# A change to a kernel

A Trainium2 kernel in Tile. Each change is traced through the code before it is run; then its result is given, and at the end why.

## The inputs

From the reference program:

~~~python
D_MODEL = 1024
BATCH = 1
SEQ = 1024
DEPTH = 1
DEC_BATCH = 8
DEC_SEQ = 1
PAST_LEN = 1024
PAGE_SIZE = 128
N_MEM = 256
NSA_HEADS = 8
NSA_KV_HEADS = 2
NSA_GROUP = NSA_HEADS // NSA_KV_HEADS
HEAD_DIM = 64
CMP_BLOCK = 32
CMP_STRIDE = 16
SEL_BLOCK = 64
SEL_TOP = 16
WINDOW = 512
Q_BLOCK = 128
N_KV_SLOTS = 4
FORCE_BONUS = 1e4
GLA_HEADS = 4
GLA_DK = 64
GLA_DV = 128
GLA_GATE_RANK = 16
GLA_GATE_TAU = 16.0
GLA_CHUNK = 64
X_HEADS = 4
X_HEAD_DIM = 128
N_BUCKETS = 32
MAX_DISTANCE = 128
D_FF = 2816
CONV_W = 3
N_BRANCH = 3
EPS = 1e-6
NEG_INF = -1e30
TINY = 1e-30
NSA_QW = NSA_HEADS * HEAD_DIM
NSA_KVW = 6 * NSA_KV_HEADS * HEAD_DIM
NSA_GW = 3 * NSA_HEADS
GLA_KW = GLA_HEADS * GLA_DK
GLA_VW = GLA_HEADS * GLA_DV
X_W = X_HEADS * X_HEAD_DIM
IN_SIZES = (NSA_QW, NSA_KVW, NSA_GW, GLA_KW, GLA_KW, GLA_VW, GLA_GATE_RANK, GLA_VW, X_W, N_BRANCH * D_MODEL)
D_IN = sum(IN_SIZES)
kernel_name = 'nsa_gla_memory_hybrid_step'
~~~

The reference program's inputs, by name, type and shape:

~~~text
x_prompt: float32 [1, 1024, 1024]
x_sample: float32 [8, 1, 1024]
cache_kv: float32 [80, 128, 4, 2, 64]
cache_win: float32 [8, 512, 2, 2, 64]
state_gla: float32 [8, 4, 64, 128]
state_conv: float32 [8, 2, 2816]
cache_mem: float32 [8, 256, 2, 4, 128]
page_table: int32 [8, 8]
mem_prompt: float32 [1, 256, 1024]
g_mix: float32 [1024]
w_in: float32 [1024, 6440]
g_nsa_q: float32 [64]
g_nsa_k: float32 [3, 64]
cmp_k_pe: float32 [32, 64]
cmp_k_w1: float32 [32, 64, 64]
cmp_k_w2: float32 [64, 64]
cmp_v_pe: float32 [32, 64]
cmp_v_w1: float32 [32, 64, 64]
cmp_v_w2: float32 [64, 64]
rel_bias: float32 [32, 8]
w_gla_gate: float32 [16, 256]
b_gla_gate: float32 [256]
g_gla_o: float32 [128]
g_mem: float32 [1024]
w_mem_kv: float32 [1024, 1024]
g_x_q: float32 [128]
g_x_k: float32 [128]
w_nsa_out: float32 [512, 1024]
w_gla_out: float32 [512, 1024]
w_x_out: float32 [512, 1024]
w_o: float32 [1024, 1024]
g_ffn: float32 [1024]
w_up: float32 [1024, 5632]
conv_w: float32 [3, 2816]
conv_b: float32 [2816]
w_down: float32 [2816, 1024]
~~~

## The kernel

This version passes the check below. Parts that the changes do not touch are left out, as marked.

~~~python
from contextlib import ExitStack
import numpy as np
import concourse.bass as bass
import concourse.tile as tile
from concourse import mybir
FT = mybir.dt.float32
FR = mybir.dt.float32r
I32 = mybir.dt.int32
AF = mybir.ActivationFunctionType
OP = mybir.AluOpType
AX = mybir.AxisListType
PSUM = bass.MemoryType.PSUM
DRAM = bass.MemoryType.DRAM
P = 128
D = 1024
S = 1024
NB = 8
# ... lines 18 to 31 stand in the diff
FT_N = FF // P
XS = 128 ** -0.5
C_Q, C_KV, C_G, C_GQ, C_GK, C_GV, C_LR, C_R, C_XQ, C_M = (
    0, 512, 1280, 1304, 1560, 1816, 2328, 2344, 2856, 3368)
SW = 1602
W_SEL, W_WIN, W_CMP = 0, 1025, 1538
def _bucket(rel):
    n = np.maximum(rel, 0)
    nf = np.maximum(n, 1).astype(np.float32)
    large = 16 + (np.log(nf / np.float32(16)) / np.float32(np.log(8.0)) * np.float32(16)).astype(np.int32)
    return np.where(n < 16, n, np.minimum(large, 31))
def _onehot(rel, ok):
    rel = np.asarray(rel).reshape(-1)
    ok = np.broadcast_to(np.asarray(ok).reshape(-1), rel.shape)
    m = np.zeros((33, rel.size), np.float32)
    m[np.where(ok, _bucket(rel), 32), np.arange(rel.size)] = 1.0
    return m
def _const_tables():
    f = {}
    p = np.arange(P)
    f["id"] = np.eye(P)
    f["mhalf"] = np.full((P, 64), -0.5)
    f["edge"] = np.where(p[None, :] > p[:, None], 0.0, NEG)
    f["glam"] = (p[:, None] <= p[None, :])
    f["gm"] = (p[:, None] // 4 == p[None, :] // 4)
    f["ohb"] = np.zeros((P, P))
# ... lines 58 to 61 left out
    f["xd"] = np.broadcast_to(np.eye(NB, 32).reshape(1, -1), (P, NB * 32))
    f["m2"] = np.stack([(p % 32) // 8 == 0, (p % 32) // 8 == 1], 1)
    f["hm"] = (p[:, None] % 8 == np.arange(8)[None, :])
    j = np.arange(17)
    f["blk"] = np.broadcast_to(j, (P, 17))
    f["forced"] = np.broadcast_to(np.where((j == 0) | (j >= 15), 1e4, 0.0), (P, 17))
    c = np.arange(P)
    ov = (c[:, None] * 16 < j[None, :] * 64 + 64) & (c[:, None] * 16 + 32 > j[None, :] * 64)
    f["ovl"] = ov & (c < 63)[:, None]
    f["s4"] = (p[:, None] % 32 == np.arange(32)[None, :])
    f["vc"] = (p >= 31)[:, None]
    f["mod8"] = (p % 8)[:, None]
    f["one"] = np.ones((P, 1))
    off, cols = {}, 0
    for k, a in f.items():
        off[k] = (cols, a.shape[1])
        cols += a.shape[1]
    big = np.concatenate([np.asarray(a, np.float32) for a in f.values()], 1)
    jj, cc = np.meshgrid(np.arange(16), np.arange(64), indexing="ij")
    sel = _onehot(1024 - (16 * cc + jj), True)
    j8, c8 = np.meshgrid(np.arange(8), np.arange(64), indexing="ij")
    wi = 8 * c8 + j8
    win = _onehot(512 - wi, wi > 0)
    cmp_ = _onehot(993 - 16 * np.arange(64), np.arange(64) < 63)
    new = _onehot(np.zeros(1, np.int64), True)
    dec = np.concatenate([sel, new, win, new, cmp_], 1)
    assert dec.shape[1] == SW
    p0, k = np.meshgrid(np.arange(16), np.arange(127), indexing="ij")
    rel = p0 + 977 - 16 * k
    cx = _onehot(rel, rel >= 0)
    rel = 255 - np.arange(383)
    near = _onehot(rel, rel >= 0)
    far = _onehot(np.full(1, 200), True)
    assert (_bucket(np.arange(113, 2000)) == 31).all()
    oh = np.concatenate([dec, cx, near, far], 1)
    return big, off, oh
_BIG, _OFF, _OH = _const_tables()
O_CX, O_NEAR, O_FAR = SW, SW + 2032, SW + 2032 + 383
N_OH = _OH.shape[1]
# ... lines 101 to 122 stand in the diff
    wp = ctx.enter_context(pool("wp"))
    dp = ctx.enter_context(tc.tile_pool(name="dp", bufs=1, space=DRAM))
    pd = ctx.enter_context(tc.tile_pool(name="pd", bufs=2, space=PSUM))
    pt = ctx.enter_context(tc.tile_pool(name="pt", bufs=2, space=PSUM))
    ps = ctx.enter_context(tc.tile_pool(name="ps", bufs=3, space=PSUM))
    po = ctx.enter_context(tc.tile_pool(name="po", bufs=1, space=PSUM))
    def bank_d():
        return pd.tile([P, 512], FT, name="bd")
    def bank_t():
        return pt.tile([P, 512], FT, name="bt")
# ... lines 133 to 136 left out
    cb = cp.tile([P, _BIG.shape[1]], FT, name="cb")
# ... lines 138 to 142 left out
    def tr(out, in_):
        k, m = in_.shape
        if m > 64:
            PE.transpose(out, in_, ident[:k, :k])
        else:
            PE.matmul(out, in_, ident[:k, :k], start=True, stop=True)
# ... lines 149 to 155 left out
    def pcopy(out, in_):
        G.tensor_scalar(out, in_, 1.0, 0.0, op0=OP.mult, op1=OP.add)
    def rstd_of(pl, ss, n, dim):
        v = pl.tile([P, n], FT, name=f"rv{n}", bufs=2)
        r = pl.tile([P, n], FT, name=f"rr{n}", bufs=2)
        k = ss.shape[0]
        V.tensor_scalar(v[:k], ss, 1.0 / dim, EPS, op0=OP.mult, op1=OP.add)
        G.tensor_tensor(r[:k], v[:k], C("mhalf")[:k, :n], op=OP.pow)
# ... lines 164 to 166 left out
        V.tensor_tensor(lo, src, hi.bitcast(FT), op=OP.subtract)
    def weights(kt, fill):
        raw = wp.tile([P, 1024], FT, name="wraw", bufs=3)
        hi = wp.tile([P, 1024], FR, name="whi", bufs=2)
        lo = wp.tile([P, 1024], FR, name="wlo", bufs=2)
        fill(raw.rearrange("p (k m) -> p k m", m=P)[:, :kt])
# ... lines 173 to 175 left out
    def mm3(out, w, ah, al, kt):
        n, last = 0, 3 * kt - 1
        for k in range(kt):
            for a, b in ((w[0], ah), (w[0], al), (w[1], ah)):
                PE.matmul(out, a[:, k], b(k), start=n == 0, stop=n == last)
                n += 1
    def dense(kt, fill, ah, al, evac, chunks=(0, 1, 2), bank=None):
        w = weights(kt, fill)
# ... lines 184 to 189 left out
    def dense_cm(jobs, ah, al):
        ws = [weights(8, fill) for fill, _ in jobs]
        for c, (c0, c1) in enumerate(CHS):
            for w, (_, evac) in zip(ws, jobs):
# ... lines 194 to 199 left out
    def bcast(pl, name, ap, n):
        t = pl.tile([P, n], FT, name=name)
        SY.dma_start(t, bass.AP(tensor=ap.tensor, offset=ap.offset, ap=[[0, P], [1, n]]))
        return t
    def norm_block(pl, xt, k, gb, hi, lo, t0):
# ... lines 205 to 210 left out
        for h in range(2):
# ... lines 212 to 215 left out
            split(hi[:, 4 * h:4 * h + 4, t0:t0 + k], lo[:, 4 * h:4 * h + 4, t0:t0 + k], bv)
# ... lines 217 to 244 left out
    o_win = A["win_p"].rearrange("b t s k d -> (b t) (s k d)")
    o_win_s = A["win_s"].rearrange("b t s k d -> b t (s k d)")
    o_mem = A["mem_kv_p"].rearrange("b (i p) s h d -> (b i) p (s h d)", p=P)
    w_in = A["w_in"].rearrange("(k p) m -> p k m", p=P)
    hctx = ExitStack()
    hp = hctx.enter_context(pool("hp"))
    h_hi = hp.tile([P, 8, NT], FR, name="h_hi")
    h_lo = hp.tile([P, 8, NT], FR, name="h_lo")
    w1 = hp.tile([P, 2, 8, 2, 64], FT, name="w1")
    w2 = hp.tile([64, 2, 64], FT, name="w2")
    hh = lambda k: h_hi[:, k]
    hl = lambda k: h_lo[:, k]
    def fill_steps():
        def raw_copy(scale=1.0):
            return lambda o, b: SC.activation(o, b, AF.Copy, scale=scale)
        def silu2(o, b):
            SC.activation(o, b, AF.Tanh, scale=0.5)
            V.scalar_tensor_tensor(o, o, 1.0, b, op0=OP.add, op1=OP.mult)
        jobs = []
        row = 0
        for c0, n, fn in ((C_XQ, 4, raw_copy()), (C_GQ, 2, raw_copy(0.125)), (C_GK, 2, raw_copy()),
                          (C_GV, 4, raw_copy()), (C_R, 4, silu2)):
            for i in range(n):
                jobs.append((c0 + i * P, d_z, row, fn))
                row += 1
        for i in [br * 8 + m for br in (2, 1, 0) for m in range(8)]:
            jobs.append((C_M + i * P, d_g, i, lambda o, x: SC.activation(o, x, AF.Tanh, scale=0.5)))
        ws = weights(8, colfill(A["w_in"], jobs[0][0]))
        for n, (c0, dst, row, fn) in enumerate(jobs):
            w = ws
            for c, (t0, t1) in enumerate(CHS):
# ... lines 276 to 294 stand in the diff
    with pool("xp") as xp:
        gmix = bcast(xp, "gmix", A["g_mix"], D)
        for i in range(9):
            xt = xp.tile([P, D], FT, name="xt", bufs=3)
            k = P if i < 8 else NB
            SY.dma_start(xt[:k], xsrc[i] if i < 8 else xdec)
            norm_block(xp, xt, k, gmix, h_hi, h_lo, i * P)
    SY.dma_start(cb[:, 192:], A["big"][:, 192:])
    SY.dma_start(gqb, bass.AP(tensor=A["g_nsa_q"].tensor, offset=0, ap=[[0, P], [1, 64]]))
    V.tensor_scalar(gqb, gqb, 0.125, None, op0=OP.mult)
    SY.dma_start(gkb, bass.AP(tensor=A["g_nsa_k"].tensor, offset=0, ap=[[0, P], [64, 3], [1, 64]]))
    SY.dma_start(bfar, bass.AP(tensor=A["rel_bias"].tensor, offset=31 * 8, ap=[[0, P], [1, 8]]))
    with pool("bt") as bt_:
# ... lines 308 to 314 left out
        for c0 in range(0, n, 512):
            w = min(512, n - c0)
            b = bank_s()
            PE.matmul(b[:8, :w], rb, oh[:, c0:c0 + w], start=True, stop=True)
# ... lines 319 to 321 left out
    def cmp_weights(pl):
        pn = pl.tile([32, P], FT, name="pen")
        for s, nm in enumerate("kv"):
            src = A[f"cmp_{nm}_w1"]
            for r in range(2):
                SY.dma_start(w1[:, s, :, r], bass.AP(tensor=src.tensor, offset=r * 65536,
# ... lines 328 to 331 left out
        V.tensor_scalar(w2, w2, 0.5, None, op0=OP.mult)
# ... lines 333 to 337 left out
        for s in range(2):
            for r in range(2):
                for jp in range(8):
                    PE.matmul(b[:1, s * 64:(s + 1) * 64], pe[:, s * 16 + r * 8 + jp:s * 16 + r * 8 + jp + 1], w1[:, s, jp, r],
# ... lines 342 to 348 left out
    def mem_kv():
        with pool("xa") as xa:
            gxk = bcast(xa, "gxk", A["g_x_k"], P)
            gmem = bcast(xa, "gmem", A["g_mem"], D)
            mt_hi = xa.tile([P, 8, 256], FR, name="mt_hi")
            mt_lo = xa.tile([P, 8, 256], FR, name="mt_lo")
# ... lines 355 to 360 left out
            for half in range(2):
                mb = [bank_s(), bank_s()]
                for kk in range(4):
                    raw = wp.tile([P, 1024], FT, name="wraw", bufs=3)
                    hi = wp.tile([P, 1024], FR, name="whi", bufs=2)
                    lo = wp.tile([P, 1024], FR, name="wlo", bufs=2)
# ... lines 367 to 369 left out
                    for i in range(2):
                        for k2 in range(2):
                            k = 2 * kk + k2
                            for x, (aa, ww) in enumerate(((mt_hi, hi), (mt_lo, hi), (mt_hi, lo))):
                                PE.matmul(mb[i], aa[:, k, i * P:(i + 1) * P], ww[:, k2 * 512:(k2 + 1) * 512],
# ... lines 375 to 388 left out
    for i in range(2, 6):
        fill, evac = kvjob(i)
        dense(8, fill, hh, hl, evac)
# ... lines 392 to 394 left out
        def qfill(raw, g=g):
            for kv in range(2):
                h = kv * 4 + g
                SY.dma_start(raw[:, :, kv * 64:kv * 64 + 64], w_in[:, :, h * 64:h * 64 + 64])
        dense(8, qfill, hh, hl, lambda c, cs, b, g=g: SC.activation(qT[g][:, cs], b, AF.Copy))
    smT = ap_.tile([P, NT], FT, name="smT")
    def small(raw):
        V.memset(raw, 0.0)
        SY.dma_start(raw[:, :, 0:24], w_in[:, :, C_G:C_G + 24])
# ... lines 404 to 415 stand in the diff
            tr(dst, kvT[s][:, ts])
        sq = atx.tile([P, 256], FT, name="ksq", bufs=2)
        SC.activation(sq[:k, :128], b1[:k, 256:384], AF.Square)
        SC.activation(sq[:k, 128:], b2[:k, :128], AF.Square)
        ss = atx.tile([P, 4], FT, name="kss", bufs=2)
        V.tensor_reduce(ss[:k], sq[:k].rearrange("p (a d) -> p a d", d=64), axis=AX.X, op=OP.add)
        r = rstd_of(atx, ss[:k], 4, 64)
        row = atx.tile([P, 768], FT, name="krow", bufs=3)
        SC.activation(row[:k, :256], b1[:k, :256], AF.Copy)
# ... lines 425 to 446 left out
        for a in range(8):
            V.scalar_tensor_tensor(qn[:k, a * 64:a * 64 + 64], bq[:k, a * 64:a * 64 + 64], r[:k, a:a + 1],
                                   gqb[:k], op0=OP.mult, op1=OP.mult)
        SY.dma_start(d_q[ts] if i < 8 else d_dec[:, 768:], qn[:k])
        bg = bank_t()
        PE.matmul(bg[:k, :24], smT[:24, ts], ident[:24, :24], start=True, stop=True)
        gsrc = bg[:k, :24].rearrange("p (h x) -> p h x", x=3)
        gdst = gates[:k, i].rearrange("p (h x) -> p h x", x=3)
        SC.activation(gdst[:, :, 0:2], gsrc[:, :, 1:3], AF.Tanh, scale=0.5)
# ... lines 456 to 463 stand in the diff
        for s in range(2):
            for kv in range(2):
                xT = pl.tile([P, 8, P], FT, name="xT", bufs=2)
                for jh in range(2):
                    Xs = X(s, kv, jh)
                    b = bank_t()
                    bvw = b[:, :4 * k].rearrange("p (a c) -> p a c", c=k)
                    for a in range(4):
                        tr(bvw[:, a], Xs[:k, a * P:(a + 1) * P])
                    copy(xT[:, 4 * jh:4 * jh + 4, :k], bvw)
                for jp in range(8):
                    PE.matmul(hv[:, 2 * s + kv], w1[:, s, jp].rearrange("p r e -> p (r e)"), xT[:, jp, :k],
# ... lines 476 to 485 left out
        V.tensor_scalar(ux, ux, 0.044715, 1.0, op0=OP.mult, op1=OP.add)
        V.tensor_tensor(ux, ux, hx, op=OP.mult)
        SC.activation(ux, ux, AF.Tanh, scale=0.7978845608028654)
        V.scalar_tensor_tensor(hx, ux, 1.0, hx, op0=OP.add, op1=OP.mult)
        ob = bank_s()
        for s in range(2):
            for kv in range(2):
                o = (2 * s + kv) * 64
                PE.matmul(ob[:k, o:o + 64], hid[:, 2 * s + kv, :k], w2[:, s], start=True, stop=True)
# ... lines 495 to 500 left out
    def nsa():
# ... lines 502 to 504 left out
        kcT = n0.tile([P, 2, 64], FR, name="kcT")
        kT = n0.tile([P, 2, 2, S], FR, name="kT")
# ... lines 507 to 510 left out
        with pool("nk") as nk_:
            for i in range(8):
# ... lines 513 to 515 left out
                ks = nk_.tile([P, 4, 2, 64], FR, name="ks", bufs=2)
# ... lines 517 to 524 left out
            SY.dma_start(nb_, bass.AP(tensor=d_near.tensor, offset=d_near.offset + 127,
                                      ap=[[382, P], [P * 383, 8], [1, 256]]))
            for h in range(8):
                SY.dma_start(cbi[:, h], bass.AP(tensor=d_cx.tensor, offset=d_cx.offset + h * 8 * 2032 + 7,
# ... lines 529 to 540 left out
            kcs = nk_.tile([64, 2, 2, 64], FR, name="kcs")
# ... lines 542 to 544 left out
                tr(b[:, kv * 64:kv * 64 + 64], kcs[:, kv].rearrange("p a d -> p (a d)").bitcast(FT))
            SC.activation(kcT.rearrange("p a c -> p (a c)"), b[:, :128], AF.Copy)
        npl = nctx.enter_context(pool("np"))
        ring = npl.ring(28 * 1024 + 512, name="pring")
        prev = None
        for qb in range(8):
            for gp in range(2):
                qn = npl.tile([P, 4, 2, 64], FT, name="aq", bufs=2)
                for dup in range(2):
                    SY.dma_start(qn[:, :, dup], d_q[qb * P:(qb + 1) * P, gp * 256:(gp + 1) * 256].rearrange(
# ... lines 555 to 568 stand in the diff
    def nsa_group(npl, ring, qn, qb, gp, kT, kcT, vS, vc2, nb_, cbi, ebi):
        qt = npl.tile([P, 2, 4, P], FR, name="qt", bufs=2)
        b = bank_t()
        for i in range(4):
            tr(b[:, i * P:(i + 1) * P], qn[:, i].rearrange("p u d -> p (u d)"))
        split(qt[:, 0], qt[:, 1], b.rearrange("p (i t) -> p i t", t=P))
        mx = npl.tile([P, 4, 3], FT, name="mx", bufs=3)
        nm = npl.tile([P, 4, 3], FT, name="nm", bufs=3)
        sm = npl.tile([P, 4, 3], FT, name="sm", bufs=3)
        rs = npl.tile([P, 4, 3], FT, name="rs", bufs=3)
# ... lines 579 to 587 left out
        def scores(i, ops):
            used, bank, seen = 512, None, {}
            cnt = {br: sum(1 for x in ops if x[0] == br) for br, *_ in ops}
            for br, kap, dst, bias in ops:
                w = dst.shape[-1]
# ... lines 593 to 596 left out
                for x in range(2):
                    PE.matmul(sp, qt[:, x, i], kap, start=x == 0, stop=x == 1)
                seen[br] = seen.get(br, 0) + 1
# ... lines 600 to 613 left out
        def rescale(t, i, br):
            G.tensor_scalar(t, t, rs[:, i, br:br + 1], 1.0, op0=OP.mult, op1=OP.mult)
        def out_blocks(br, n, k0, tiles, first):
            for kb in range(n):
                b = bank_t()
                for i in range(4):
                    g2, kv = divmod(i, 2)
                    tr(b[:, (2 * kv + g2) * P:(2 * kv + g2 + 1) * P], tiles[i][:, kb * P:(kb + 1) * P])
                pT = npl.tile([P, 2, 256], FT, name="pT", bufs=3)
                copy(pT.rearrange("p k q -> p (k q)"), b)
                for kv in range(2):
                    PE.matmul(ob[kv * 64:kv * 64 + 64, :256], vS[:, br, k0 + kb, kv * 64:kv * 64 + 64], pT[:, kv],
# ... lines 626 to 628 left out
        for i in range(4):
# ... lines 630 to 632 left out
            Ss.append(t)
            ops = []
            for c0 in range(0, nf, 512):
                w = min(512, nf - c0)
                ops.append((0, kT[:, 0, kv, c0:c0 + w], t[:, c0:c0 + w], bfar[:, h:h + 1].to_broadcast([P, w])))
            ops.append((0, kT[:, 0, kv, nf:nk * P], t[:, nf:], nb_[:, h, 256 - nn * P:]))
# ... lines 639 to 644 left out
        yield
        e = 1 if qb >= 4 else 0
        wf = (nw - nn - e) * P
        for i in range(4):
# ... lines 649 to 651 left out
            Sw.append(t)
            ops = []
            if e:
                ops.append((1, kT[:, 1, kv, w0 * P:w0 * P + P], t[:, :P], ebi[:, h]))
            u0 = (7 - qb) * 8
            ops.append((2, kcT[:, kv], pc[:, kv, g2], cbi[:, h, u0:u0 + 64]))
            if wf:
                ops.append((1, kT[:, 1, kv, (w0 + e) * P:(w0 + e) * P + wf], t[:, e * P:e * P + wf],
                            bfar[:, h:h + 1].to_broadcast([P, wf])))
            ops.append((1, kT[:, 1, kv, nf:nk * P], t[:, e * P + wf:], nb_[:, h, 256 - nn * P:]))
# ... lines 662 to 672 left out
        yield
        out_blocks(0, nk, 0, Ss, True)
        yield
# ... lines 676 to 681 left out
        for g2 in range(2):
            for kv in range(2):
                PE.matmul(ob[kv * 64:kv * 64 + 64, g2 * P:(g2 + 1) * P],
# ... lines 685 to 690 left out
    def nsa_decode(dn):
# ... lines 692 to 695 left out
        for t in range(4):
            SY.dma_start(pti[:, t:t + 1], bass.AP(tensor=A["page_table"].tensor, offset=16 * t,
# ... lines 698 to 706 left out
        SY.dma_start(rb[:32], bass.AP(tensor=A["rel_bias"].tensor, offset=0, ap=[[8, 32], [0, 4], [1, 8]]))
        bias = dn.tile([R, SW], FT, name="dbias")
        for c0 in range(0, SW, 256):
# ... lines 710 to 713 left out
            PE.matmul(b[:R, :w], rb.rearrange("p a h -> p (a h)"), ohd[:, :w], start=True, stop=True)
# ... lines 715 to 733 left out
        for t in range(4):
            Gt = dn.tile([P, 16, 4, 128], FT, name="Gt")
            G.indirect_dma_start(out=Gt.rearrange("p j s f -> p (j s f)"), out_offset=None, in_=crow,
                                 in_offset=bass.IndirectOffsetOnAxis(ap=idx[:, t:t + 1], axis=0))
            Wt = dn.tile([P, 8, 2, 128], FT, name="Wt")
            SY.dma_start(Wt.rearrange("p j s f -> p (j s f)"), cwin[2 * t:2 * t + 2].rearrange("b c f -> (b c) f"))
            for b2 in range(2):
                SY.dma_start(bass.AP(tensor=o_win_s.tensor, offset=o_win_s.offset + ((2 * t + b2) * 512 + 7) * 256,
                                     ap=[[8 * 256, 63], [1, 2048]]),
                             Wt[b2 * 64 + 1:b2 * 64 + 64].rearrange("p j s f -> p (j s f)"))
                SY.dma_start(o_win_s[2 * t + b2:2 * t + b2 + 1, 0:7].rearrange("b t f -> b (t f)"),
                             Wt[b2 * 64:b2 * 64 + 1, 1:8].rearrange("p j s f -> p (j s f)"))
            def mkX(s, kv, jh, Gt=Gt):
# ... lines 747 to 755 stand in the diff
            kap = [Gt[:, j, 2] for j in range(16)] + [Wt[:, j, 0] for j in range(8)] + [kc]
            vap = [Gt[:, j, 3] for j in range(16)] + [Wt[:, j, 1] for j in range(8)] + [vc]
            pos = [j * 64 for j in range(16)] + [W_WIN + j * 64 for j in range(8)] + [W_CMP]
            for r0 in (0, 16):
                cols = [list(range(j, min(j + 4, 25))) for j in range(r0, min(r0 + 16, 25), 4)]
                KTs = []
                for js in cols:
                    b = bank_t()
                    for x, j in enumerate(js):
# ... lines 765 to 767 left out
                    KTs.append(KT)
                sb = bank_s()
                for b2 in range(2):
                    for i, js in enumerate(cols):
                        n = len(js)
                        PE.matmul(sb[32 * i:32 * i + 32, :n * 64].rearrange("p (j c) -> p j c", c=64), qz[:, t, b2],
                                  KTs[i][:, :n, b2 * 64:b2 * 64 + 64], start=b2 == 0, stop=b2 == 1)
                for i, js in enumerate(cols):
                    n = len(js) * 64
                    copy(Sd[:, pos[js[0]]:pos[js[0]] + n], sb[32 * i:32 * i + 32, :n])
            sb = bank_s()
            for x in range(2):
                for b2 in range(2):
                    PE.matmul(sb[:R, x:x + 1], qz[:, t, b2], knT[:, x, 2 * t + b2:2 * t + b2 + 1],
# ... lines 782 to 788 stand in the diff
                V.tensor_scalar(nm[:, br:br + 1], mx[:, br:br + 1], -1.0, None, op0=OP.mult)
                SC.activation(Sd[:, o:o + w], Sd[:, o:o + w], AF.Exp, bias=nm[:, br:br + 1], accum_out=sm[:, br:br + 1])
            def biased(br, o, w):
                V.tensor_tensor_reduce(out=Sd[:, o:o + w], in0=Sd[:, o:o + w], in1=bias[:, o:o + w], scale=1.0,
                                       scalar=-3e38, op0=OP.add, op1=OP.max, accum_out=mx[:, br:br + 1])
            biased(2, W_CMP, 64)
            smax(2, W_CMP, 64)
            pcn = dn.tile([R, 64], FT, name="pcn")
            V.reciprocal(rr[:, 2:3], sm[:, 2:3])
# ... lines 798 to 803 left out
            PE.matmul(b[:R, :17], pcT, C("ovl", 64), start=True, stop=True)
            imp = dn.tile([R, 17], FT, name="imp")
            V.tensor_copy(imp, b[:R, :17])
            b = bank_t()
            PE.matmul(b[:R, :17], C("gm", R)[:, :R], imp, start=True, stop=True)
            sc = dn.tile([R, 17], FT, name="sc")
            V.tensor_tensor(sc, b[:R, :17], C("forced", R), op=OP.add)
            mn = dn.tile([R, 2], FT, name="mn_")
            V.tensor_reduce(mn[:, 0:1], sc, axis=AX.X, op=OP.min)
# ... lines 813 to 819 stand in the diff
            smax(1, W_WIN, 513)
            V.tensor_tensor(Sd[:, :1025], Sd[:, :1025], bias[:, :1025], op=OP.add)
            s3 = Sd[:, :1024].rearrange("p (j c) -> p j c", c=64)
            V.tensor_tensor(s3, s3, dm.rearrange("p a b -> p (a b)")[:, None, :].to_broadcast([R, 16, 64]), op=OP.add)
            V.tensor_reduce(mx[:, 0:1], Sd[:, :1025], axis=AX.X, op=OP.max)
            smax(0, 0, 1025)
            b = bank_t()
            PE.matmul(b[:R, :24], C("ohb", NB)[:, 32 * t:32 * t + 32], gates[:NB, 8], start=True, stop=True)
            gt = dn.tile([R, 8, 3], FT, name="gtd")
            V.tensor_tensor(gt, b[:R, :24].rearrange("p (h x) -> p h x", x=3),
                            C("hm", R)[:, :, None].to_broadcast([R, 8, 3]), op=OP.mult)
            gr = dn.tile([R, 3], FT, name="grd")
            V.tensor_reduce(gr, gt.rearrange("p h x -> p x h"), axis=AX.X, op=OP.add)
            V.reciprocal(rr, sm)
            V.tensor_tensor(gr, gr, rr, op=OP.mult)
# ... lines 835 to 841 stand in the diff
                br = 0 if j0 < 16 else (1 if j0 < 24 else 2)
                pdp = dn.tile([R, 4, 2, 64], FT, name="pdp", bufs=2)
                for b2 in range(2):
                    G.tensor_scalar(pdp[:, :n, b2], Sd[:, pos[j0]:pos[j0] + n * 64].rearrange("p (j c) -> p j c", c=64),
                                    g2[:, br, b2:b2 + 1], 1.0, op0=OP.mult, op1=OP.mult)
                b = bank_t()
                for x in range(n):
                    tr(b[:, x * R:(x + 1) * R], pdp[:, x].rearrange("p b c -> p (b c)"))
                pT = dn.tile([P, 4, R], FT, name="dpT", bufs=3)
                copy(pT[:, :n], b[:, :n * R].rearrange("p (x r) -> p x r", r=R))
                for x in range(n):
                    j = j0 + x
                    PE.matmul(ob[32 * x:32 * x + 32, :P], pT[:, x], vap[j],
# ... lines 855 to 858 left out
            for a in range(2):
                PE.matmul(vb[:R, a * P:(a + 1) * P], C("ohb", NB)[:, 32 * t:32 * t + 32],
# ... lines 861 to 868 left out
            PE.matmul(b[:, :R], od, C("s4"), start=True, stop=True)
# ... lines 870 to 873 left out
    def xatt():
        with pool("xk") as xk:
# ... lines 876 to 881 left out
            mk_hi = xk.tile([P, 4, 256], FR, name="mk_hi")
            mk_lo = xk.tile([P, 4, 256], FR, name="mk_lo")
# ... lines 884 to 892 left out
            with pool("xb") as xa:
                xq_hi = xa.tile([P, 4, S], FR, name="xq_hi")
                xq_lo = xa.tile([P, 4, S], FR, name="xq_lo")
                sb = bank_s()
                for h in range(4):
# ... lines 898 to 900 left out
                    SC.activation(xsq, xq, AF.Square)
                    V.tensor_scalar(xq_hi[:, h], xq[:, :S], gxq, None, op0=OP.mult)
                    V.scalar_tensor_tensor(xq_lo[:, h], xq[:, :S], gxq, xq_hi[:, h].bitcast(FT),
                                           op0=OP.mult, op1=OP.subtract)
                    V.tensor_scalar(xqd[:, h], xq[:, S:], gxq, None, op0=OP.mult)
                    V.tensor_copy(xsd[:, h, :NB], xsq[:, S:])
                    for i in range(8):
                        PE.matmul(sb[:, h * 8 + i:h * 8 + i + 1], xsq[:, i * P:(i + 1) * P], C("one"),
                                  start=True, stop=True)
# ... lines 910 to 916 stand in the diff
                        for x in range(2):
                            h = 2 * hf + x
                            o = b[:, x * 256:(x + 1) * 256]
                            for n, (q_, k_) in enumerate(((xq_hi, mk_hi), (xq_hi, mk_lo), (xq_lo, mk_hi))):
                                PE.matmul(o, q_[:, h, i * P:(i + 1) * P], k_[:, h], start=n == 0, stop=n == 2)
                        mx = xa.tile([P, 2], FT, name="xmx", bufs=3)
                        V.tensor_reduce(mx, b.rearrange("p (x m) -> p x m", x=2), axis=AX.X, op=OP.max, negate=True)
                        nm = xa.tile([P, 2], FT, name="xnm", bufs=3)
                        V.tensor_tensor(nm, mx, xr[:, 0:32].rearrange("p (h i) -> p i h", h=4)[:, i, 2 * hf:2 * hf + 2],
# ... lines 926 to 934 left out
                        for x in range(2):
                            G.tensor_scalar(pr[:, x], pr[:, x], rc[:, x:x + 1], 1.0, op0=OP.mult, op1=OP.mult)
# ... lines 937 to 942 left out
                        pts.append(pT)
                    ob = bank_o()
                    for h in range(4):
                        for m in range(2):
                            PE.matmul(ob[:, h * P:(h + 1) * P], mkv[:, m, 512 + h * P:512 + (h + 1) * P],
                                      pts[h // 2][:, h % 2, m], start=m == 0, stop=m == 1)
                    ot = xa.tile([P, 512], FT, name="xot", bufs=2)
                    copy(ot, ob)
                    SY.dma_start(d_o[2].rearrange("(h p) t -> p h t", p=P)[:, :, i * P:(i + 1) * P],
                                 ot.rearrange("p (h t) -> p h t", t=P))
            with pool("xd") as xd:
                xm = C("xd").rearrange("p (b c) -> p b c", c=32)[:, None].to_broadcast([P, 4, NB, 32])
                qz = xd.tile([P, 4, NB, 32], FT, name="xqz")
                V.tensor_tensor(qz, xm, xqd[:, :, :, None].to_broadcast([P, 4, NB, 32]), op=OP.mult)
                vv = xd.tile([P, NB, 2, 512], FT, name="xvv")
# ... lines 958 to 964 stand in the diff
                    kTt = xd.tile([P, 4, 2, P], FT, name="xkT", bufs=2)
                    for m in range(2):
                        tb = bank_t()
                        for h in range(4):
                            tr(tb[:, h * P:(h + 1) * P], kk[:, m, h * P:(h + 1) * P])
                        copy(kTt[:, :, m], tb.rearrange("p (h t) -> p h t", t=P))
                    for h in range(4):
                        PE.matmul(sb[32 * h:32 * h + 32, :256], qz[:, h, b], kTt[:, h].rearrange("p m t -> p (m t)"),
                                  start=b == 0, stop=b == NB - 1)
# ... lines 974 to 988 left out
                for b in range(NB):
                    for m in range(2):
                        for h in range(4):
                            PE.matmul(ob[32 * h:32 * h + 32, :P], pz[:, m, h, b], vv[:, b, m, h * P:(h + 1) * P],
                                      start=b == 0 and m == 0, stop=b == NB - 1 and m == 1)
                on = xd.tile([P, P], FT, name="dxo")
                copy(on, ob[:, :P])
                tb = bank_t()
                tr(tb[:, :P], on)
                V.tensor_copy(odec[:, 2], tb[:, :P].rearrange("p (h c) -> p h c", c=32)[:, :, :NB])
    def gla():
        with pool("gp") as gpl:
# ... lines 1001 to 1014 left out
            for a in range(2):
                for c0, c1 in CHS:
                    b = bank_s()
                    PE.matmul(b[:, :c1 - c0], wg[:, a * P:(a + 1) * P], lrT[:, c0:c1], start=True, stop=True)
# ... lines 1019 to 1049 left out
            Sst = gpl.tile([P, 2, P], FT, name="Sst")
            elast = gpl.tile([P, 2, 8], FT, name="elast")
            for a in range(2):
                for c in range(8):
                    V.tensor_tensor_scan(la[:, a, c * P:(c + 1) * P], ones, la[:, a, c * P:(c + 1) * P], 0.0,
                                         op0=OP.mult, op1=OP.add)
                SC.activation(elast[:, a], la[:, a, :S].rearrange("p (c t) -> p c t", t=P)[:, :, P - 1], AF.Exp)
            qz_ = []
            for i in range(4):
                t = gpl.tile([P, 2, 320], FT, name=f"qz{i}_")
# ... lines 1060 to 1066 stand in the diff
                for a in range(2):
                    cc = la[:, a, c * P:(c + 1) * P]
                    qq = qg[:, a, c * P:(c + 1) * P]
                    kk = kg[:, a, c * P:(c + 1) * P]
                    dm = gpl.tile([P, P], FT, name="dm", bufs=2)
                    c2 = cc.rearrange("p (x t) -> p x t", t=64)
                    V.tensor_tensor(dm.rearrange("p (x t) -> p x t", t=64), c2,
                                    c2[:, :, 31:32].to_broadcast([P, 2, 64]), op=OP.subtract)
                    e1 = gpl.tile([P, 5, P], FT, name="e1", bufs=2)
                    SC.activation(e1[:, 0], dm, AF.Exp)
# ... lines 1077 to 1084 left out
                    G.tensor_tensor(w[:, 0], kk, e1[:, 1], op=OP.mult)
# ... lines 1086 to 1091 left out
                    G.tensor_tensor(w[:, 1], kk, e1[:, 3], op=OP.mult)
                    V.tensor_tensor(w[:, 2, :64], kk[:, :64], e1[:, 4, :64], op=OP.mult)
                    for h2 in range(2):
                        o = (2 * a + h2) * P
                        PE.matmul(ab[:, o:o + 64], w[:, 0], qz[:, h2, :64], start=True, stop=True)
                        PE.matmul(ab[0:64, o + 64:o + P], w[:, 2, :64], qz[:, h2, 256:320], start=True, stop=True)
                        PE.matmul(ab[64:P, o + 64:o + P], w[:, 0, 64:], qz[:, h2, 64:128], start=True, stop=True)
# ... lines 1099 to 1101 left out
                    for h2 in range(2):
                        PE.matmul(ub[h2 * 64:h2 * 64 + 64, a * P:(a + 1) * P], kt_[:, a, h2 * 64:h2 * 64 + 64],
# ... lines 1104 to 1108 left out
                for h in range(4):
                    a, h2 = divmod(h, 2)
                    PE.matmul(ob[:, h * P:(h + 1) * P], att[:, h], vn[:, c, h * P:(h + 1) * P], start=True, stop=c == 0)
                    if c:
                        PE.matmul(ob[:, h * P:(h + 1) * P], qz_[2 * (c % 2) + a][:, h2, 128:256], Sst[:, a],
# ... lines 1114 to 1121 left out
                on = gpl.tile([P, 512], FT, name="gon", bufs=1)
                V.tensor_tensor(on.rearrange("p (h e) -> p h e", e=P), ob.rearrange("p (h e) -> p h e", e=P),
                                r[:, :, None].to_broadcast([P, 4, P]), op=OP.mult)
                tb = bank_t()
                for h in range(4):
                    tr(tb[:, h * P:(h + 1) * P], on[:, h * P:(h + 1) * P])
# ... lines 1128 to 1133 left out
        with pool("gdl") as gdl:
# ... lines 1135 to 1153 left out
            for b in range(NB):
                vb = gdl.tile([P, 2, P], FT, name="vb", bufs=2)
                for h2 in range(2):
                    SY.dma_start(vb[h2 * 64:h2 * 64 + 64],
                                 bass.AP(tensor=d_v.tensor, offset=d_v.offset + b * 512 + h2 * P,
                                         ap=[[0, 64], [256, 2], [1, P]]))
                for a in range(2):
# ... lines 1161 to 1164 left out
                    PE.matmul(ob[r0:r0 + 32, :P], qz[:, a, b], sd[:, b, a], start=b < 4 and a == 0,
                              stop=b >= 4 and a == 1)
            for a in range(2):
                SY.dma_start(A["gla_s"].rearrange("b (a x) d e -> a (x d) b e", a=2)[a], sd[:, :, a])
            r = rstd_heads(gdl, "d", ob[:, :P], P, 1, P)
            on = gdl.tile([P, P], FT, name="don")
            V.tensor_scalar(on, ob[:, :P], r[:, 0:1], None, op0=OP.mult)
            tb = bank_t()
            tr(tb[:, :P], on)
            for h in range(4):
# ... lines 1175 to 1191 stand in the diff
    m_lo = fq.tile([P, 8, NT], FR, name="m_lo")
    with pool("mo", side="right") as mo:
        acc = mo.tile([P, 8, NT], FT, name="acc")
        for n, (br, wname) in enumerate(((2, "w_x_out"), (1, "w_gla_out"), (0, "w_nsa_out"))):
            o_hi, o_lo = [], []
            for h in range(4):
                of = mo.tile([P, NT], FT, name="of", bufs=2)
                SY.dma_start(of[:, :S], d_o[br][h * P:(h + 1) * P])
                V.tensor_copy(of[:, S:], odec[:, br, h])
                o_hi.append(mo.tile([P, NT], FR, name="o_hi", bufs=5))
                o_lo.append(mo.tile([P, NT], FR, name="o_lo", bufs=5))
                split(o_hi[h], o_lo[h], of)
            for m in range(8):
# ... lines 1205 to 1213 left out
                def mevac(c, cs, b, m=m, n=n, tg=tg):
# ... lines 1215 to 1217 left out
                    tmp = mo.tile([P, CW], FT, name="mtmp", bufs=2)[:, :b.shape[-1]]
                    V.scalar_tensor_tensor(tmp, tg[:, cs], 1.0, b, op0=OP.add, op1=OP.mult)
                    G.tensor_tensor(acc[:, m, cs], acc[:, m, cs], tmp, op=OP.add)
# ... lines 1221 to 1226 left out
    with pool("wo", side="right") as wo:
        w_o = A["w_o"].rearrange("(k p) m -> k p m", p=P)
        oh_, ol_ = [], []
        for k in range(8):
            raw = wp.tile([P, 1024], FT, name="wraw", bufs=3)
            SY.dma_start(raw, w_o[k])
            oh_.append(wo.tile([P, D], FR, name=f"oh{k}"))
            ol_.append(wo.tile([P, D], FR, name=f"ol{k}"))
            split(oh_[k], ol_[k], raw)
        gffn = bcast(wo, "gffn", A["g_ffn"], D)
        for i in (8, 0, 1, 2, 3, 4, 5, 6, 7):
# ... lines 1238 to 1241 left out
            for hf in range(2):
# ... lines 1243 to 1245 left out
                for j in range(8):
                    for a_, w_ in ((m_hi, oh_), (m_lo, oh_), (m_hi, ol_)):
                        PE.matmul(b[:k], a_[:, j, ts], w_[j][:, cs], start=n == 0, stop=n == 23)
# ... lines 1249 to 1279 left out
    for gi, grp in enumerate(groups):
        ats = []
        for f in grp:
# ... lines 1283 to 1286 left out
            def gevac(c, cs, b, gx_=gx_, dv=dv):
                n = b.shape[-1] - (NB if c == 2 else 0)
# ... lines 1289 to 1296 left out
            G.tensor_scalar(cv[:, :n], gx_[:, :n], cwt[:, 0, f:f + 1], cwt[:, 3, f:f + 1], op0=OP.mult, op1=OP.add)
# ... lines 1298 to 1300 left out
            a_hi = fp.tile([P, NT], FR, name="a_hi", bufs=5)
            a_lo = fp.tile([P, NT], FR, name="a_lo", bufs=5)
            cvd = cv[:, 2 + S:2 + S + 24].rearrange("p (b x) -> p b x", x=3)[:, :, 0]
            def uevac(c, cs, b, cv=cv, cvd=cvd, a_hi=a_hi, a_lo=a_lo):
                w = b.shape[-1]
                n = w - (NB if c == 2 else 0)
                t = fp.tile([P, CW], FT, name="au", bufs=2)
# ... lines 1308 to 1312 left out
            ats.append((a_hi, a_lo))
        last = gi == len(groups) - 1
# ... lines 1315 to 1320 left out
        if not last:
# ... lines 1322 to 1327 left out
        for k in range(2):
            raw = wp.tile([P, 1024], FT, name="wraw", bufs=3)
            hi = wp.tile([P, 1024], FR, name="whi", bufs=2)
            lo = wp.tile([P, 1024], FR, name="wlo", bufs=2)
            SY.dma_start(raw, wd[:, k])
            split(hi, lo, raw)
            wl.append((hi, lo))
# ... lines 1335 to 1343 left out
        xl = fq.tile([P, 8, NT], FR, name="m_hi").bitcast(FT)
        xe = fq.tile([P, 8, NT], FR, name="m_lo").bitcast(FT)
# ... lines 1346 to 1348 left out
        for c, (c0, c1) in enumerate(CHS):
            cs = slice(c0, c1)
            for m in range(8):
# ... lines 1352 to 1354 left out
                for k in range(2):
                    for w_, a_ in ((0, 0), (0, 1), (1, 0)):
                        PE.matmul(b, wl[k][w_][:, ms], ats[k][a_][:, cs], start=n == 0, stop=n == 5)
                        n += 1
                devac(m, c, cs, b)
            for i in ((0, 1, 2), (3, 4, 5), (6, 7, 8))[c]:
                k = P if i < 8 else NB
                xt = xl[:, i, :D] if i < 8 else xe[:, 0, :D]
                for hf in range(2):
                    b = bank_t()
                    for a in range(4):
                        tr(b[:k, a * P:(a + 1) * P], yacc[:, 4 * hf + a, i * P:i * P + k])
                    V.tensor_tensor(xt[:k, hf * 512:(hf + 1) * 512], xt[:k, hf * 512:(hf + 1) * 512], b[:k], op=OP.add)
                if i < 8:
# ... lines 1369 to 1374 stand in the diff
        "g_x_k", "w_nsa_out", "w_gla_out", "w_x_out", "w_o", "g_ffn", "w_up", "conv_w", "conv_b", "w_down"]
_OUTS = [("y_p", (1, 1024, 1024)), ("y_s", (8, 1, 1024)), ("rows_p", (1, 1024, 4, 2, 64)),
         ("win_p", (1, 512, 2, 2, 64)), ("gla_p", (1, 4, 64, 128)), ("conv_p", (1, 2, 2816)),
         ("mem_kv_p", (1, 256, 2, 4, 128)), ("rows_s", (8, 1, 4, 2, 64)), ("win_s", (8, 512, 2, 2, 64)),
         ("gla_s", (8, 4, 64, 128)), ("conv_s", (8, 2, 2816))]
def build(inputs):
    import concourse.bacc as bacc
    nc = bacc.Bacc("TRN2", target_bir_lowering=False, num_devices=1)
    arrays = {n: np.ascontiguousarray(inputs[n]) for n in _INS}
    arrays["big"], arrays["oh"] = _BIG, _OH
    A = {}
    for n, a in arrays.items():
        A[n] = nc.dram_tensor(f"in_{n}", a.shape, mybir.dt.from_np(a.dtype), kind="ExternalInput").ap()
    for n, shape in _OUTS:
        A[n] = nc.dram_tensor(f"out_{n}", shape, FT, kind="ExternalOutput").ap()
# ... lines 1390 to 1393 left out
def kernel(**inputs):
# ... lines 1395 to 1397 left out
    return tuple(r.results[0][f"out_{n}"] for n, _ in _OUTS)
~~~

## The check

Each version is built for the chip and then run in the instruction-level simulator with its race detector on. The run must end, and the outputs must be finite and agree with the reference within bounds. A version can fail by a data race, a semaphore race, a deadlock, NaN or inf, wrong values, a read of memory that it has not written, or a refusal by the build. The simulator fills memory that was never written with NaN and refuses most reads of bytes that still belong to an earlier tile. Tile gives a tile its slot at its first write; tiles of one tag take their slots in the order in which the code first writes them, while other ready work may be reordered; a deadlock over slots is found when the kernel is built. The race detector takes semaphore waits and drains, with what follows from them, as order. Queue order serves between TensorE's matmuls and transposes, except in the row-tile case below; on another engine it does not order a compute instruction's write after an earlier compute instruction's read, whatever the distance. It also counts as data races, when nothing orders them, two engines on one PSUM bank and 32-partition quadrant, reads included; two matmuls from different row tiles of one tiling mode into one bank and quadrant; and two Pool instructions in which different Q7 cores both read or both write the same 16 partitions, the cores being counted from each operand's start partition. A wait on an engine's compute instruction covers its earlier compute instructions. Most reads of SBUF or PSUM bytes last written under another tensor's name are refused, padding included.

## Change 1, to the kernel above

~~~diff
--- before.py
+++ after.py
@@ -18,14 +18,7 @@
 NT = S + NB
 CHS = ((0, 384), (384, 768), (768, NT))
 CW = 384
-LOW = 30000
-T_NAT = 0
-T_NSA = (0, 0, 0, 0)
-T_DEC = (0, 0, 0, 0, 0)
-T_X = 0
-T_XD = 0
-T_GLA = 0
-R_NSA = R_DEC = R_X = R_GLA = 0.0
+FILL = {}
 EPS = 1e-6
 NEG = -1e30
 FF = 2816
@@ -101,22 +94,28 @@
 def body(ctx, tc, A):
     nc = tc.nc
     V, SC, G, TE, SY = nc.vector, nc.scalar, nc.gpsimd, nc.tensor, nc.sync
-    pace = dict(rate=0.0, owed=0.0)
+    pace = dict(on=False, at=0, done=0)
+    def pinned(ins):
+        if pace["on"]:
+            tc.keep_in_program_order(ins)
+        return ins
+    def filled():
+        if pace["on"]:
+            tick(FILL.get(pace["at"], 0))
+            pace["at"] += 1
     class PE:
         @staticmethod
         def matmul(out, lhsT, rhs, start, stop):
-            TE.matmul(out, lhsT, rhs, start=start, stop=stop)
-            n = int(np.prod(rhs.shape[1:]))
-            owe(n if rhs.dtype == FR else 4 * n)
+            filled()
+            i = pinned(TE.matmul(out, lhsT, rhs, start=start, stop=stop))
+            if pace["on"]:
+                _LOG.append(i.ins.name)
         @staticmethod
         def transpose(out, in_, idn):
-            TE.transpose(out, in_, idn)
-            owe(2 * idn.shape[1])
-    def owe(cols):
-        pace["owed"] += pace["rate"] * cols
-        while pace["owed"] > 8 * CW:
-            pace["owed"] -= 8 * CW
-            tick()
+            filled()
+            i = pinned(TE.transpose(out, in_, idn))
+            if pace["on"]:
+                _LOG.append(i.ins.name)
     def pool(name, side=None):
         return tc.tile_pool(name=name, bufs=1, side=side, reuse_waits="tile")
     cp = ctx.enter_context(pool("cp"))
@@ -276,19 +275,24 @@
                 b = bank_d()[:, :t1 - t0]
                 for k in range(8):
                     for x, (wi, act) in enumerate(((0, h_hi), (0, h_lo), (1, h_hi))):
-                        TE.matmul(b, w[wi][:, k], act[:, k, t0:t1], start=k == 0 and x == 0, stop=k == 7 and x == 2)
-                    if k in (2, 5):
-                        yield
+                        last = k == 7 and x == 2
+                        pinned(TE.matmul(b, w[wi][:, k], act[:, k, t0:t1], start=k == 0 and x == 0, stop=last))
+                        if not last:
+                            yield 1
                 if c == 0 and n + 1 < len(jobs):
                     ws = weights(8, colfill(A["w_in"], jobs[n + 1][0]))
                 st = hp.tile([P, CW], FT, name="st", bufs=4)[:, :t1 - t0]
                 fn(st, b)
                 SY.dma_start(dst[row * P:(row + 1) * P, t0:t1], st)
-                yield
+                yield 1
     fg = fill_steps()
-    def tick(n=1):
+    def tick(n):
         for _ in range(n):
-            next(fg, None)
+            if next(fg, None) is None:
+                return
+            pace["done"] += 1
+    def need(tiles):
+        tick(max(0, tiles * 72 - pace["done"]))
     actx = ExitStack()
     ap_ = actx.enter_context(pool("ap"))
     kvT = [ap_.tile([P, NT], FT, name=f"kvT{i}") for i in range(6)]
@@ -404,12 +408,12 @@
         SY.dma_start(raw[:, :, 32:48], w_in[:, :, C_LR:C_LR + 16])
     dense(8, small, hh, hl, lambda c, cs, b: SC.activation(smT[:, cs], b, AF.Copy))
     SY.dma_start(d_lr, smT[32:48])
+    pace["on"] = True
     atx = actx.enter_context(pool("at"))
     cmp_weights(atx)
     for i in range(9):
         k = P if i < 8 else NB
         ts = slice(i * P, i * P + k)
-        tick(T_NAT)
         b1, b2 = bank_t(), bank_t()
         for s in range(6):
             dst = b1[:k, s * P:(s + 1) * P] if s < 4 else b2[:k, (s - 4) * P:(s - 3) * P]
@@ -456,8 +460,6 @@
         SC.activation(gdst[:, :, 2], gsrc[:, :, 0], AF.Tanh, scale=0.5)
         V.tensor_scalar(gates[:k, i], gates[:k, i], 1.0, 0.5, op0=OP.add, op1=OP.mult)
     actx.close()
-    with tc.high_priority(offset=-LOW):
-        tick(1000)
     def compress(pl, X, k):
         hb = bank_s()
         hv = hb[:, :4 * k].rearrange("p (a c) -> p a c", c=k)
@@ -555,14 +557,10 @@
                         "p (a d) -> p a d", d=64))
                 g = nsa_group(npl, ring, qn, qb, gp, kT, kcT, vS, vc2, nb_, cbi, ebi)
                 next(g)
-                tick(T_NSA[0])
                 if prev:
                     next(prev, None)
-                tick(T_NSA[1])
                 next(g)
-                tick(T_NSA[2])
                 next(g)
-                tick(T_NSA[3])
                 prev = g
         next(prev, None)
         nctx.close()
@@ -747,9 +745,7 @@
                 X = dn.tile([P, 512], FT, name="Xd", bufs=2)
                 pcopy(X.rearrange("p (j d) -> p j d", d=64), Gt[:, 8 * jh:8 * jh + 8, s, kv * 64:kv * 64 + 64])
                 return X
-            tick(T_DEC[0])
             kc, vps = compress(dn, mkX, P)
-            tick(T_DEC[1])
             vc = dn.tile([P, 128], FT, name="vcd", bufs=2)
             SC.activation(vc, vps, AF.Copy)
             Sd = dn.tile([R, SW], FT, name="Sd")
@@ -782,7 +778,6 @@
                               start=b2 == 0, stop=b2 == 1)
             V.tensor_copy(Sd[:, 1024:1025], sb[:R, 0:1])
             V.tensor_copy(Sd[:, 1537:1538], sb[:R, 1:2])
-            tick(T_DEC[2])
             st = dn.tile([R, 4, 3], FT, name="dst_", bufs=2)
             mx, nm, sm, rr = (st[:, i] for i in range(4))
             def smax(br, o, w):
@@ -813,7 +808,6 @@
             V.scalar_tensor_tensor(imp, sc, mn[:, 0:1], C("blk", R), op0=OP.is_equal, op1=OP.mult)
             V.tensor_reduce(mn[:, 1:2], imp, axis=AX.X, op=OP.max)
             V.tensor_scalar(sc, C("blk", R), mn[:, 1:2], NEG, op0=OP.is_equal, op1=OP.mult)
-            tick(T_DEC[3])
             dm = dn.tile([R, 16, 4], FT, name="dmm")
             V.tensor_copy(dm, sc[:, :16, None].to_broadcast([R, 16, 4]))
             biased(1, W_WIN, 513)
@@ -835,7 +829,6 @@
             g2 = dn.tile([R, 3, 2], FT, name="g2d")
             V.tensor_tensor(g2, gr[:, :, None].to_broadcast([R, 3, 2]), C("m2", R)[:, None, :].to_broadcast([R, 3, 2]),
                             op=OP.mult)
-            tick(T_DEC[4])
             ob = bank_o()
             for j0 in range(0, 25, 4):
                 n = min(4, 25 - j0)
@@ -910,7 +903,6 @@
                     PE.matmul(sb[32 * h:32 * h + 32, 32:33], xsd[:, h], C("one"), start=True, stop=True)
                 xr = rstd_of(xk, sb[:, :33], 33, P)
                 for i in range(8):
-                    tick(T_X)
                     pts = []
                     for hf in range(2):
                         b = bank_s()
@@ -958,7 +950,6 @@
                 sb = bank_o()
                 cm = A["cache_mem"].rearrange("b (m p) s h d -> b p m s (h d)", p=P)
                 for b in range(NB):
-                    tick(T_XD)
                     kk = xd.tile([P, 2, 512], FT, name="xkk", bufs=2)
                     SY.dma_start(kk, cm[b, :, :, 0])
                     SY.dma_start(vv[:, b], cm[b, :, :, 1])
@@ -1060,7 +1051,6 @@
                 V.memset(t, 0.0)
                 qz_.append(t)
             for c in range(8):
-                tick(T_GLA)
                 ab = bank_s()
                 ub = bank_o()
                 kt_ = gpl.tile([P, 2, P], FT, name="kt_", bufs=2)
@@ -1175,17 +1165,15 @@
                 src = tb[:, :P].rearrange("p (m x h) -> p x m h", m=4, h=4)[:, 0:2, :, h]
                 V.scalar_tensor_tensor(odec[:, 1, h].rearrange("p (x m) -> p x m", x=2), src, go,
                                        rd[:, h].rearrange("p (x m) -> p x m", x=2), op0=OP.mult, op1=OP.mult)
-    pace["rate"] = R_NSA
     nsa()
-    pace["rate"] = R_DEC
     with pool("dn") as dn:
         nsa_decode(dn)
-    pace["rate"] = R_X
+    need(4)
     xatt()
-    pace["rate"] = R_GLA
+    need(16)
     gla()
-    pace["rate"] = 0.0
-    tick(1000)
+    need(38)
+    pace["on"] = False
     hctx.close()
     fq = ctx.enter_context(pool("fq"))
     m_hi = fq.tile([P, 8, NT], FR, name="m_hi")
@@ -1369,6 +1357,7 @@
                     SY.dma_start(A["y_p"].rearrange("b (i p) d -> (b i) p d", p=P)[i], xt)
                 else:
                     SY.dma_start(A["y_s"].rearrange("b t d -> (b t) d"), xt[:k])
+_LOG = []
 _INS = ["x_prompt", "x_sample", "cache_kv", "cache_win", "state_gla", "state_conv", "cache_mem", "page_table",
         "mem_prompt", "g_mix", "w_in", "g_nsa_q", "g_nsa_k", "cmp_k_pe", "cmp_k_w1", "cmp_k_w2", "cmp_v_pe",
         "cmp_v_w1", "cmp_v_w2", "rel_bias", "w_gla_gate", "b_gla_gate", "g_gla_o", "g_mem", "w_mem_kv", "g_x_q",
~~~

### Trace

1. The hunks, in order.
- Constants: `LOW`, `T_*` and `R_*` go; `FILL = {}` comes in.
- `PE`: `owe` goes. `pinned`, `filled` and `_LOG` come in; while `pace["on"]` holds, each TensorE instruction is passed to `tc.keep_in_program_order`.
- `fill_steps`: one yield per matmul, matmuls pinned. It touches PSUM tag `bd`, tags `wraw`, `whi`, `wlo`, `st`, and DRAM `d_z`, `d_g`.
- `tick` counts into `pace["done"]`; `need(tiles)` ticks up to `tiles * 72`.
- `pace["on"] = True` is set before `cmp_weights`.
- The `tick(1000)` under `high_priority` after `actx.close()` is removed.
- All `tick(T_*)` calls are removed.
- The tail becomes `need(4)`, `xatt()`, `need(16)`, `gla()`, `need(38)`; the last `tick(1000)` is removed.
- `_LOG = []` is defined at module level.

2. What did the removed ticks do? Every `T_*` was 0 and every rate 0.0, so `tick(T_*)` and `owe` traced nothing. The one live call was `tick(1000)` after `actx.close()`. The old generator yielded 3 times per chunk, 9 per job, well under 1000 in all. So the passing version traced the whole fill before `nsa()`.

3. Does `filled` trace fill work now? `FILL.get(pace["at"], 0)` on an empty dict gives 0, and no printed line fills the dict. Only the three `need` calls advance `fg`. `_LOG` exists before `body` runs, and `tick` is defined before `pace["on"]` turns true, so both names resolve.

4. Yields per job. A chunk has 8 × 3 = 24 matmuls. 23 of them yield through `if not last: yield 1`. The 24th is followed by the evacuation, the `dma_start` to `dst` and one more `yield 1`. That makes 24 per chunk and, with three entries in `CHS`, 72 per job, matching `tiles * 72`. After 72n ticks the generator rests just past the last DMA of job n−1.

5. Number of jobs. The first loop gives 4 + 2 + 2 + 4 + 4 = 16 jobs into `d_z`, rows 0 to 15. The second runs `for i in [br * 8 + m for br in (2, 1, 0) for m in range(8)]`, which gives 24 jobs into `d_g`. The total is 40 jobs, 2880 yields. The constant in `need(38)` disagrees: it asks for 2736 ticks.

6. Resolving 38 against 40.
- `need(4)`: ticks 1 to 288, jobs 0 to 3, `d_z` rows 0 to 3 (`C_XQ`).
- `need(16)`: ticks 289 to 1152, jobs 4 to 15, `d_z` rows 4 to 15.
- `need(38)`: ticks 1153 to 2736, jobs 16 to 37.
- The `d_g` order is 16..23 (jobs 16 to 23), 8..15 (jobs 24 to 31), 0..7 (jobs 32 to 39). Job 37 is row block 5.
- Jobs 38 and 39 are row blocks 6 and 7 of `d_g`, rows 768 to 1023.
After `need(38)` come `pace["on"] = False` and `hctx.close()`. With `on` false `filled` does nothing, and the old closing `tick(1000)` is removed. No printed line advances `fg` again, and the pool `hp` holding `h_hi`, `h_lo` and `st` is closed. Those two blocks are never written.

7. Who reads them? The merge loops over `(2, "w_x_out"), (1, "w_gla_out"), (0, "w_nsa_out")` and `for m in range(8)`, and `mevac` computes `(tg + 1.0) * b`. That is the form that turns the `Tanh` with `scale=0.5` of the `d_g` jobs into a sigmoid gate. The load of `tg` stands in lines 1205 to 1213, which are left out. The printed index `br * 8 + m` and the width `N_BRANCH * D_MODEL` give one gate block for every pair (br, m). Branch 0 with m = 6 and 7 therefore has no computed gate anywhere in the printed code, and those outputs cannot be right.

8. How does the fault show? `d_g` holds unwritten bytes, which the simulator fills with NaN. Its allocation is left out; `dp` is the DRAM pool. If the gate comes from there, NaN enters `tg`, then `tmp`, then `acc[:, 6]` and `acc[:, 7]`, then `m_hi`, and the `w_o` matmuls contract over all eight j, so `y_p` and `y_s` go NaN. The first event in that chain is a DMA read of DRAM that was never written. It is the same on every schedule.

9. Do `xatt` and `gla` find their inputs traced? `xatt` uses `xq` for four heads, rows 0 to 3, traced by `need(4)` just before it. `gla` uses rows 4 to 15, traced by `need(16)`. `nsa` and `nsa_decode` now precede all fill work; their printed lines read `d_q`, `gates`, `Gt` and `Wt`, none of which the fill writes. The writes precede the reads in trace order, which is what Tile builds its waits from.

10. Slots under pinned order: can a cycle form? At `c == 0` of job n, `weights` for job n+1 is traced. Tags `whi` and `wlo` have `bufs=2`: one slot holds job n, the other job n+1. The slot for n+1 was freed by the last matmul of job n−1, which is earlier in TensorE order. Across `xatt` the weights of job 4 hold one slot of each tag, and across `gla` those of job 16. The call to `mem_kv`, which takes the same tags, is left out. If it falls inside `xatt`, its four `kk` trips per half use each `hi`, `lo` pair and release it before the next, so one free slot would serve by count. The printed lines show no cycle.

11. The orphan weights. At `c == 0` of job 37, `n + 1 < len(jobs)` holds, so job 38's weights are loaded and split and never read. Their release depends only on their writers, so later `dense` calls get the slots back.

12. PSUM. `bd` has `bufs=2`. Each chunk's group opens with `start=k == 0 and x == 0` in its own bank, and every `need` stops on a chunk boundary, so no group is left open. The width is at most 384 columns, inside one bank. No operand, dtype or engine changes. Space is unchanged: `hp` lives until `hctx.close()` in both versions.

13. Removed waits. The kernel has no hand-written semaphores, and removing `high_priority` changes priority only. On `keep_in_program_order` the Trainium skill does not say, so a refusal there is possible but is not shown by any line.

14. Weighing. A refusal or slot deadlock at build would come first, but neither follows from the printed lines. The shortfall of two jobs, steps 5 and 6, is certain. The merge for branch 0 at m = 6 should be the first to need `d_g` rows 768 to 895, which nothing writes. The forecast is a failure on that read of unwritten memory, with NaN in `y_p` and `y_s` as the close alternative should the read pass unflagged.

Verdict before the run: it reads memory that it has not written, or goes out of bounds (chance of passing: 5 in 100).

### Result

The version produced NaN or inf.

~~~text
NonfiniteError: d_g_91 has 132096 nan elements, 100%
~~~

## Trying a fix

Steps 5, 6 and 8 found this fault. The 132096 elements of `d_g_91` are 128 × 1032, one row block of `P` by `NT`. At 100% NaN it fits a block of job 38 or 39, which `need(38)` leaves untraced; the repair must reach all 40 jobs.

~~~diff
--- before.py
+++ after.py
@@ -1173,5 +1173,5 @@
     need(16)
     gla()
-    need(38)
+    need(40)
     pace["on"] = False
     hctx.close()
~~~

`need(40)` raises the target to 40 × 72 = 2880 ticks, so jobs 38 and 39 are evacuated into `d_g` before `hctx.close()` and before the merge reads them. The two jobs repeat the slot pattern of the earlier ones, job 38 uses the weights already loaded, and no tile is added. The remaining risk is a wrong value or race that the NaN stop hid, or a slot cycle among the extra pinned matmuls; neither follows from the printed lines. Chance of passing: 90 in 100.

The patched version passed the check.

The run confirms that all 40 jobs traced before `hctx.close()` end the NaN; the patched version was not run on a chip. The patch cures the fault and keeps the pinned, counted fill. The forecast's "no tile is added" is false: job 39 takes new `wraw`, `whi` and `wlo` tiles and both jobs new `bd` and `st` tiles; no tag is added. A plain `tick` to exhaustion after `need(38)` would be another place to mend.

## Why change 1 failed

The rule comes from the code: every gate block of `d_g` must be written before the merge. With `FILL = {}` only `need` advances the generator. Before the change two `tick(1000)` calls protected the blocks: the one after `actx.close()` ran the old generator through all its 40 × 9 = 360 yields, and the closing one would have drained any remainder. A chip would be harmed too (not run): no instruction computes the last two gate blocks, so the merge would use whatever the DRAM held.

The trace in hindsight. Steps 5 and 6 decided it, and their counts hold on recount. Step 14 named the cause but not the form of the report: it offered either a flagged unwritten read or "NaN in `y_p` and `y_s`", while the message is a non-finite check on `d_g` itself. Steps 7 and 8 rested on left-out lines, the load of `tg` and the allocation of `d_g`; the message supports them. Step 10 rested on the left-out call to `mem_kv`. The failing version got through the build, which settles the doubts of steps 10, 11 and 13 for it: no slot deadlock and no refusal of `keep_in_program_order`. The patched version passed with jobs 38 and 39 added, so no other fault hid behind the NaN in this check.

To carry over. When a generator that emits kernel work is advanced by counted ticks and its final drain is removed, count the jobs and the yields per job, and compare their product with the last tick target. Any shortfall that reaches into a job's writes leaves a buffer block that no instruction writes.
